# A change to a kernel

A Trainium2 kernel in raw Bass for eight cores. Each change is traced through the code before it is run; then its result is given, and at the end why.

## The inputs

From the reference program:

~~~python
D_MODEL = 1024
BATCH = 1
SEQ = 1024
DEPTH = 1
CHUNK = 64
WINDOW = 128
WIN_CHUNKS = WINDOW // CHUNK
HEAD_DIM = 64
N_Q_HEADS = 8
N_KV_HEADS = 2
Q_PER_KV = N_Q_HEADS // N_KV_HEADS
ATTN_WIDTH = N_Q_HEADS * HEAD_DIM
KV_WIDTH = N_KV_HEADS * HEAD_DIM
ROPE_THETA = 10000.0
CONV_WIDTH = D_MODEL // 2
CONV_K = 3
D_FF = 2816
FFN_RES = 0.5
ALPHA = (2.0 * DEPTH) ** 0.25
BETA = (8.0 * DEPTH) ** -0.25
LN_EPS = 1e-5
N_COND = 9
MAX_OFFSET = 1 << 14
SPLIT_Q = ATTN_WIDTH
SPLIT_K = SPLIT_Q + KV_WIDTH
SPLIT_V = SPLIT_K + KV_WIDTH
SPLIT_CB = SPLIT_V + CONV_WIDTH
SPLIT_CC = SPLIT_CB + CONV_WIDTH
SPLIT_CX = SPLIT_CC + CONV_WIDTH
SPLIT_GA = SPLIT_CX + D_MODEL
IN_WIDTH = SPLIT_GA + D_MODEL
kernel_name = "hybrid_swa_shortconv_macaron_encoder"
~~~

The reference program's inputs, by name, type and shape, before any split over the cores:

~~~text
x: float32 [1, 1024, 1024]
c: float32 [1, 1024]
positions: int32 [1, 1024]
w_cond: float32 [1, 1024, 9216]
b_cond: float32 [1, 9216]
ffn1_w1: float32 [1, 1024, 2816]
ffn1_w3: float32 [1, 1024, 2816]
ffn1_w2: float32 [1, 2816, 1024]
ln1_g: float32 [1, 1024]
ln1_b: float32 [1, 1024]
w_in: float32 [1, 1024, 4352]
attn_sinks: float32 [1, 8]
conv_w: float32 [1, 3, 512]
w_branch_attn: float32 [1, 512, 1024]
w_branch_conv: float32 [1, 512, 1024]
w_out: float32 [1, 1024, 1024]
ln2_g: float32 [1, 1024]
ln2_b: float32 [1, 1024]
ffn2_w1: float32 [1, 1024, 2816]
ffn2_w3: float32 [1, 1024, 2816]
ffn2_w2: float32 [1, 2816, 1024]
ln3_g: float32 [1, 1024]
ln3_b: float32 [1, 1024]
~~~

## The kernel

This version passes the check below. Parts that the changes do not touch are left out, as marked.

~~~python
from contextlib import ExitStack
import concourse.bass as bass
from concourse import mybir
import numpy as np
F32 = mybir.dt.float32
F32R = mybir.dt.float32r
I32 = mybir.dt.int32
ALU = mybir.AluOpType
ACT = mybir.ActivationFunctionType
AX = mybir.AxisListType
P = 128
CORES = 8
D = 1024
SEQ = 1024
TOK = SEQ // CORES
CHUNK = 64
HALO = CHUNK
KEYS = HALO + TOK
BAND = 2 * CHUNK
KD = D // P
D_FF = 2816
HEAD_DIM = 64
Q_HEADS = 8
KV_HEADS = 2
GROUP = Q_HEADS // KV_HEADS
ATTN_WIDTH = Q_HEADS * HEAD_DIM
CONV_WIDTH = D // 2
CONV_TILES = CONV_WIDTH // P
CONV_K = 3
N_COND = 9
ALPHA = 2.0 ** 0.25
FFN_RES = 0.5
LN_EPS = 1e-5
SCALE = HEAD_DIM ** -0.5
MASKED = -3.0e38
ROPE_THETA = 10000.0
ROPE_HALF = HEAD_DIM // 2
UNIT = 2048
NB = 512
RAW_SLOTS = 9
WARM_UP = 4
SPLIT_SLOTS = 4
AHEAD = 2
FF_CHUNKS = [NB] * (D_FF // NB) + [D_FF % NB]
N_CHUNKS = len(FF_CHUNKS)
TOGETHER = [2, 1]
def ffn_units(first, together):
    gate, up, down, at = [], [], [], first
    def take(chunk):
        nonlocal at
        n = D * FF_CHUNKS[chunk] // (P * UNIT)
        at += n
        return list(range(at - n, at))
    for j in range(N_CHUNKS):
        gate.append(take(j))
        up.append(take(j))
        if j == together - 1:
            units = list(range(first, at))
            for i in range(together):
                gate[i], up[i] = units[2 * i::2 * together], units[2 * i + 1::2 * together]
        if j == together:
            down += [take(i) for i in range(together)]
        elif j > together:
            down.append(take(j - 1))
    down.append(take(N_CHUNKS - 1))
    return gate, up, down, at
GATE1, UP1, DOWN1, at_ = ffn_units(0, TOGETHER[0])
FFN1_UNITS = at_
MIX_PARTS = [("q", 2), ("gate_b", 2), ("kv", 1), ("gate_c", 2), ("conv_x", 2), ("ma0", 2),
             ("ma1", 2), ("mc0", 2), ("mc1", 2), ("a0", 1), ("c0", 1), ("a1", 1), ("c1", 1),
             ("out", 4)]
MIX = {}
for name_, n_ in MIX_PARTS:
    MIX[name_] = list(range(at_, at_ + n_))
    at_ += n_
MIX_END = at_
GATE2, UP2, DOWN2, N_WEIGHTS = ffn_units(MIX_END, TOGETHER[1])
FFN = [(GATE1, UP1, DOWN1), (GATE2, UP2, DOWN2)]
PLAIN_PARTS = ["q", "gate_b", "ma0", "ma1", "mc0"]
PLAIN = {w for p in PLAIN_PARTS for w in MIX[p]} | {GATE2[0][0], UP2[0][0]}
TAIL = [N_WEIGHTS - 2, N_WEIGHTS - 1]
TAIL_PIECES = [(0, 0, 256), (0, 256, 512), (1, 0, 512), (0, 512, 768), (0, 768, 1024),
               (1, 512, 768), (1, 768, 1024)]
PLAIN |= set(TAIL)
SPLIT = [w for w in range(N_WEIGHTS) if w not in PLAIN]
SPLIT_NO = {w: i for i, w in enumerate(SPLIT)}
N_COND_UNITS = N_COND * KD // 2
def cond_blocks(c):
    if c < KD:
        return [(1, c), (0, c)]
    v, m = divmod(c - KD, KD // 2)
    return [(2 + v, 2 * m), (2 + v, 2 * m + 1)]
N_START = 4 * TOGETHER[0]
START = [("cond", 0), ("cond", 1), ("weight", 0), ("weight", 1), ("cond", 2), ("cond", 3),
         ("weight", 2), ("weight", 3), ("cond", 4), ("cond", 5), ("weight", 4), ("weight", 5),
         ("cond", 6), ("weight", 6), ("weight", 7), ("cond", 7)]
def stream_order():
    order, c = list(START), KD
    after = {}
    with_ffn = 14
    for i in range(with_ffn):
        after[N_START + 2 + i * (FFN1_UNITS - N_START - 2) // with_ffn] = 1
    for part, n in (("gate_c", 0), ("gate_c", 1), ("conv_x", 0), ("conv_x", 1), ("ma0", 0),
                    ("ma0", 1), ("ma1", 0), ("mc0", 0), ("mc1", 0), ("q", 1)):
        after[MIX[part][n]] = 1
    after[UP2[1][1]], after[UP2[3][1]], after[DOWN2[4][0]] = 1, 1, 2
    for w in range(N_START, N_WEIGHTS):
        order.append(("weight", w))
        for _ in range(after.get(w, 0)):
# ... lines 110 to 113 left out
STREAM = stream_order()
PLACE = {u: s for s, u in enumerate(STREAM)}
N_ROWS = 6
T_BCOND = 0
T_LN = T_BCOND + N_COND * KD
T_CONV = T_LN + N_ROWS * KD
T_SINK = T_CONV + CONV_K * CONV_TILES
T_INV = T_SINK + Q_HEADS
T_EPS = T_INV + ROPE_HALF
T_HASHALO = T_EPS + 1
T_MASK = T_HASHALO + 1
T_EYE = T_MASK + 1
T_ALL = T_EYE + P
TWO_PI = 2.0 * np.pi
# ... lines 128 to 130 left out
ROUND = float(1.5 * 2.0 ** 23)
PI_BELOW = float(np.nextafter(np.float32(np.pi), np.float32(0)))
Y = 4
YH = 6
Y_PARTS = [[(0, 512, Y), (512, 1024, Y + 1)], [(0, 512, Y), (512, 768, Y + 1), (768, 1024, 7)]]
GATE_BANK = [[0, 4] + [0] * (N_CHUNKS - 2), [2] * N_CHUNKS]
UP_BANK = [[2, 6] + [2] * (N_CHUNKS - 2), [3] * N_CHUNKS]
TURN_BANK = [UP_BANK[0], [6] * N_CHUNKS]
SCORE_BANK = [4, 6]
WARM_BANK = 6
ROW_BANK = [0, 2, 0, 2, 2, 0]
C_BANK, X_BANK, XH_BANK = 6, 4, 6
FIRST_TILES = [[(k, 0, part) for k in range(4) for part in range(2)]
# ... lines 144 to 148 left out
GATE_ROW_CHUNK = [4, N_CHUNKS - 1]
GROW_BANK = [0, 5, 0]
RESIDUAL_CHUNKS = [2, 3]
def encoder_block(nc, stream, c_row, x_t, x_main, x_halo, table, pos, out):
    with ExitStack() as ctx:
        def sem(name):
            return ctx.enter_context(nc.semaphore(name))
        at = [nc.sbuf_base + (-nc.sbuf_base) % 32]
        def place(name, shape, dt=F32, offset=None):
            size = 4 * int(np.prod(shape[1:]))
            size += (-size) % 32
            if offset is None:
                offset = at[0]
                at[0] += size
            t = nc.alloc_sbuf_tensor_at(name, shape, dt, offset=offset)
            return t, offset + size
        raw, _ = place("raw", [P, RAW_SLOTS, UNIT])
        w_hi, _ = place("w_hi", [P, SPLIT_SLOTS, UNIT], F32R)
        w_lo, _ = place("w_lo", [P, RAW_SLOTS, UNIT], F32R, nc.sbuf_base + (-nc.sbuf_base) % 32)
        h_a, _ = place("h_a", [P, KD, 2 * P], F32R)
        h_b, _ = place("h_b", [P, KD, P], F32R)
        h_full, _ = place("h_full", [P, KD, KEYS])
        silu_c, _ = place("silu_c", [P, D])
        xm, _ = place("xm", [P, D])
        pre, _ = place("pre", [P, D])
        ln_rows, _ = place("ln_rows", [P, N_ROWS, D])
        grow, _ = place("grow", [P, D])
        tab, _ = place("tab", [P, T_ALL])
        pos_i, _ = place("pos_i", [P, 2], I32)
        pos_f, _ = place("pos_f", [P, 2])
        mod, _ = place("mod", [P, N_COND, KD])
        base, _ = place("base", [P, 2, KD])
        coef0, _ = place("coef0", [P, 2, KD])
        coef, _ = place("coef", [P, 2, 2, KD])
        gcol, _ = place("gcol", [P, KD])
        gate_col, _ = place("gate_col", [P, 3, KD])
        stats, _ = place("stats", [P, 2, 6 * len(Y_PARTS[1])])
        mv, _ = place("mv", [P, 2, 2])
        std, _ = place("std", [P, 2, 1])
        rstd, _ = place("rstd", [P, 2, 1])
        ang, _ = place("ang", [P, 2, ROPE_HALF])
        turn, _ = place("turn", [P, 2, ROPE_HALF])
        turns, _ = place("turns", [P, 2, ROPE_HALF])
        cos_t, _ = place("cos_t", [P, 2, ROPE_HALF])
        sin_t, _ = place("sin_t", [P, 2, ROPE_HALF])
        nsin_t, _ = place("nsin_t", [P, 2, ROPE_HALF])
        soft, _ = place("soft", [P, 6, Q_HEADS])
        warm, _ = place("warm", [P, 1])
        ones, _ = place("ones", [P, P])
# ... lines 198 to 207 left out
        hi_start, _ = place("hi_start", [P, SPLIT_SLOTS, UNIT], F32R, ffn_end)
# ... lines 209 to 221 left out
        gc_at = o
        gate_c, o = place("gate_c", [P, CONV_WIDTH], F32, o)
        gc_s, o = place("gc_s", [HALO, CONV_WIDTH], F32, o)
        gch_at = o
# ... lines 226 to 229 left out
        gate_b, o = place("gate_b", [P, CONV_WIDTH], F32, o)
        u_t, o = place("u_t", [P, CONV_TILES, CONV_K - 1 + TOK], F32, o)
        c_t, o = place("c_t", [P, CONV_TILES, TOK], F32, o)
        cv_a, o = place("cv_a", [P, CONV_TILES, P], F32R, o)
        cv_b, o = place("cv_b", [P, CONV_TILES, P], F32R, o)
        at_a, o = place("at_a", [P, GROUP, P], F32R, o)
        at_b, o = place("at_b", [P, GROUP, P], F32R, o)
        sig_a, o = place("sig_a", [P, D], F32, o)
        late = o
        xh, o = place("xh", [HALO, D], F32, late)
        pre_h, o = place("pre_h", [HALO, D], F32, o)
        y_s, o = place("y_s", [HALO, D], F32, o)
        end = o
        prob, o = place("prob", [P, Q_HEADS, BAND], F32, late)
        prob_t, o = place("prob_t", [P, Q_HEADS, P], F32, o)
        mg_t, o = place("mg_t", [P, NB], F32, o)
        end = max(end, o)
        sig_c, _ = place("sig_c", [P, D], F32, t2_at)
        mg_a, _ = place("mg_a", [P, KD, P], F32R, gc_at)
        mg_b, _ = place("mg_b", [P, KD, P], F32R, gch_at)
        mg, _ = place("mg", [P, D], F32, late)
        g_t, o = place("g_t", [P, 2 * len(TAIL), P], F32, ffn_end)
        assert end <= nc.sbuf_usable_end, (end, nc.sbuf_usable_end)
        ps = ctx.enter_context(nc.psum_tensor("ps", [P, 8, NB], F32))
        def hi_tile(w):
            i = SPLIT_NO[w]
            if SPLIT_SLOTS <= i < N_START:
                return hi_start[:, i - SPLIT_SLOTS, :]
            return w_hi[:, i % SPLIT_SLOTS, :]
        eye = tab[:, T_EYE:T_EYE + P]
        eye_h = tab[0:HALO, T_EYE:T_EYE + HALO]
        has_halo = tab[:, T_HASHALO:T_HASHALO + 1]
        c_one = grow[0:1, :]
        xh_first = pre[0:HALO, :]
        raw_in = [sem(f"raw_in{i}") for i in range(RAW_SLOTS)]
        tab_in, c_in = sem("tab_in"), sem("c_in")
        xm_in, xh_in, pos_in = sem("xm_in"), sem("xh_in"), sem("pos_in")
        ones_made, c_spread, x_turned, xt_read, xh_kept = (
            sem("ones_made"), sem("c_spread"), sem("x_turned"), sem("xt_read"), sem("xh_kept"))
        tail_in = [sem(f"tail_in{i}") for i in range(len(TAIL_PIECES))]
        stored = sem("stored")
        hi_done, lo_done, cond_done, unit_mm = (sem("hi_done"), sem("lo_done"), sem("cond_done"),
                                                sem("unit_mm"))
        silu_c_done = sem("silu_c_done")
# ... lines 274 to 283 left out
        varh_done, stdh_done, xnh_done, xnh_turned = (sem("varh_done"), sem("stdh_done"),
                                                      sem("xnh_done"), sem("xnh_turned"))
        hh_made, hh_ready = sem("hh_made"), sem("hh_ready")
        angles_done, trig_done = sem("angles_done"), sem("trig_done")
        q_roped, k_roped, kh_roped, v_read, kv_moved, v_halo = (
            sem("q_roped"), sem("k_roped"), sem("kh_roped"), sem("v_read"), sem("kv_moved"),
            sem("v_halo"))
        qk_turned, qk_read, scores_mm, max_done, exp_done, sums_done, prob_done = (
            sem("qk_turned"), sem("qk_read"), sem("scores_mm"), sem("max_done"),
            sem("exp_done"), sem("sums_done"), sem("prob_done"))
        prob_turned, probt_read, av_mm, at_hi, at_ready = (
            sem("prob_turned"), sem("probt_read"), sem("av_mm"), sem("at_hi"), sem("at_ready"))
        gc_read, gc_moved, cx_moved, u_done, uh_done, gb_read = (
            sem("gc_read"), sem("gc_moved"), sem("cx_moved"), sem("u_done"), sem("uh_done"),
            sem("gb_read"))
        u_turned, ut_read, tap_done, conv_done, cv_hi, cv_ready = (
            sem("u_turned"), sem("ut_read"), sem("tap_done"), sem("conv_done"), sem("cv_hi"),
            sem("cv_ready"))
        sig_done, mg_done, mg_turned, mg_hi, mg_ready = (
            sem("sig_done"), sem("mg_done"), sem("mg_turned"), sem("mg_hi"), sem("mg_ready"))
        y_ready, out_part = sem("y_ready"), sem("out_part")
        dve_step = sem("dve_step")
        block = ctx.enter_context(nc.Block())
        @block.sync
        def _(sp):
            def slot_free(s):
                if s >= RAW_SLOTS:
                    kind, n = STREAM[s - RAW_SLOTS]
                    if kind == "weight":
                        sp.wait_ge(unit_mm, n + 1)
                    else:
                        sp.wait_ge(cond_done, 2 * n + 2)
            def load_unit(s):
                slot_free(s)
                sp.dma_start(raw[:, s % RAW_SLOTS, :], stream[s]).then_inc(raw_in[s % RAW_SLOTS], 16)
            sp.dma_start(c_one, c_row).then_inc(c_in, 16)
            sp.dma_start(tab[:, :], table).then_inc(tab_in, 16)
            for s in range(len(STREAM) - len(TAIL)):
                load_unit(s)
                if s == 0:
                    sp.dma_start(xm[:, :], x_main).then_inc(xm_in, 16)
                    sp.dma_start(xh_first, x_halo).then_inc(xh_in, 16)
            def tail_columns(t, lo, hi):
                return t.rearrange("p (t d) -> p t d", d=D)[:, :, lo:hi]
            for w in TAIL:
                slot_free(PLACE[("weight", w)])
            for piece, (i, lo, hi) in enumerate(TAIL_PIECES):
                s = PLACE[("weight", TAIL[i])]
                sp.dma_start(tail_columns(raw[:, s % RAW_SLOTS, :], lo, hi),
                             tail_columns(stream[s], lo, hi)).then_inc(tail_in[piece], 16)
            for n in range(2):
                cols = slice(n * NB, (n + 1) * NB)
                sp.wait_ge(y_ready, n + 1)
                sp.dma_start(out[:, cols], xm[:, cols]).then_inc(stored, 16)
            sp.wait_ge(stored, 32)
        @block.tensor
        def _(pe):
            def products(dst, a, b, hi, lo, first, last):
                pe.matmul(dst, a, hi, start=first, stop=False)
                pe.matmul(dst, b, hi, start=False, stop=False)
                return pe.matmul(dst, a, lo, start=False, stop=last)
            def halo_products(dst, a, hi, lo, first, last):
                pe.matmul(dst, a, hi, start=first, stop=False)
                return pe.matmul(dst, a, lo, start=False, stop=last)
            def split_parts(w, cols):
                return (hi_tile(w)[:, cols],
                        w_lo[:, PLACE[("weight", w)] % RAW_SLOTS, cols])
            def plain_tile(w, kk, bank, k):
                s = PLACE[("weight", w)]
                slot = s % RAW_SLOTS
                if kk == 0:
                    pe.wait_ge(raw_in[slot], 16 * (s // RAW_SLOTS + 1))
                mm = pe.matmul(ps[:, bank, :], h_full[:, k, 0:P],
                               raw[:, slot, kk * NB:(kk + 1) * NB], start=(k == 0),
                               stop=(k == KD - 1))
                if kk == UNIT // NB - 1:
                    mm.then_inc(unit_mm, 1)
            def unit_tile(units, i, kk, bank, width, a, b, halo):
                w, depth = units[i], UNIT // width
                k = i * depth + kk
                if kk == 0:
                    pe.wait_ge(lo_done, SPLIT_NO[w] + 1)
                first, last = k == 0, k == len(units) * depth - 1
                hi, lo = split_parts(w, slice(kk * width, (kk + 1) * width))
                mm = products(ps[:, bank, 0:width], a[:, k, 0:P], b[:, k, :], hi, lo, first, last)
                if halo is not None:
                    mm = halo_products(ps[:, halo, 0:width], a[:, k, P:2 * P], hi, lo, first, last)
                if kk == depth - 1:
                    mm.then_inc(unit_mm, 1)
            def project(units, bank, width, a=h_a, b=h_b, halo=None, between=None):
                for i in range(len(units)):
                    for kk in range(UNIT // width):
                        unit_tile(units, i, kk, bank, width, a, b, halo)
                    if i == 0 and between is not None:
                        between()
            def project_plain(units, bank, ready=None):
                depth = UNIT // NB
                for i, w in enumerate(units):
                    for kk in range(depth):
                        if ready is not None:
                            ready(i * depth + kk)
                        plain_tile(w, kk, bank, i * depth + kk)
            def project_own(units, bank):
                for i, w in enumerate(units):
                    for kk in range(UNIT // NB):
                        if w in PLAIN:
                            plain_tile(w, kk, bank, i * (UNIT // NB) + kk)
                        else:
                            unit_tile(units, i, kk, bank, NB, h_a, h_b, None)
            def turn_g(f, j):
                pe.wait_ge(g_done, f * N_CHUNKS + j + 1)
                if f == 0:
                    pe.wait_ge(gh_done, j + 1)
                for t in range(FF_CHUNKS[j] // P):
                    cols = slice(t * P, (t + 1) * P)
                    mm = pe.transpose(ps[:, TURN_BANK[f][j], cols], g[:, cols], eye)
                if f == 0:
                    for t in range(FF_CHUNKS[j] // P):
                        mm = pe.transpose(ps[:, TURN_BANK[f][j] + 1, t * HALO:(t + 1) * HALO],
                                          g_h[:, t * P:(t + 1) * P], eye_h)
                mm.then_inc(g_turned, 1)
            def down_unit(f, j, i, own=True, halo=True):
                w = FFN[f][2][j][i]
                pe.wait_ge(g_ready, f * N_CHUNKS + j + 1)
                pe.wait_ge(lo_done, SPLIT_NO[w] + 1)
                final = w == FFN[f][2][-1][-1]
                for n, (c0, c1, bank) in enumerate(Y_PARTS[f]):
# ... lines 411 to 424 left out
            def tail_piece(piece):
                i, lo, hi = TAIL_PIECES[piece]
                s = PLACE[("weight", TAIL[i])]
                c0, bank = next((c0, bank) for c0, c1, bank in Y_PARTS[1] if c0 <= lo < c1)
                pe.wait_ge(g_ready, 2 * N_CHUNKS - 1 + i)
                pe.wait_ge(tail_in[piece], 16)
                for t in range(2):
                    mm = pe.matmul(ps[:, bank, lo - c0:hi - c0], g_t[:, 2 * i + t, :],
                                   raw[:, s % RAW_SLOTS, t * D + lo:t * D + hi],
                                   start=False, stop=(i == 1 and t == 1))
                return mm
            def last_downs():
                tail_piece(0)
                tail_piece(1)
                tail_piece(2).then_inc(y_half, 1)
                gate_half_row(1)
                tail_piece(3)
                tail_piece(4)
                tail_piece(5).then_inc(y_half, 1)
                tail_piece(6).then_inc(y_half, 1)
            def row(bank, col):
                for k in range(KD):
                    mm = pe.transpose(ps[:, bank + k // 4, (k % 4) * P:(k % 4 + 1) * P],
                                      col[:, k:k + 1].broadcast_to([P, P]), eye)
                return mm
            def gate_row(i):
                pe.wait_ge(gate_made, i + 1)
                row(GROW_BANK[i], gate_col[:, i, :]).then_inc(grow_mm, 1)
            def gate_half_row(n):
                pe.wait_ge(gate_made, 3 + n)
                for k in range(4):
                    mm = pe.transpose(ps[:, GROW_BANK[2] + n, k * P:(k + 1) * P],
                                      gate_col[:, 2, 4 * n + k:4 * n + k + 1].broadcast_to([P, P]),
                                      eye)
                mm.then_inc(grow_mm, 1)
            def ln_row(r):
                row(ROW_BANK[r], tab[:, T_LN + r * KD:T_LN + (r + 1) * KD]).then_inc(rows_mm, 1)
            def ffn(f, ready):
                gate, up, down = FFN[f]
                done, first = f * N_CHUNKS, TOGETHER[f]
                def halo(bank):
                    return bank + 1 if f == 0 else None
# ... lines 467 to 474 left out
                for j in range(first, N_CHUNKS):
                    last = j - 1 if j > first else 0
                    pe.wait_ge(silu_done, done + last + 1)
                    if f == 0:
                        pe.wait_ge(gate_sum, last + 1)
                        if j == GATE_ROW_CHUNK[f] + 1:
                            pe.wait_ge(grow_ready, 1)
# ... lines 482 to 484 left out
                    if j == first == 2:
                        turn_g(f, 1)
                    pe.wait_ge(g_done, done + last + 1)
                    if f == 0:
                        pe.wait_ge(g_ready, last + 1)
                    bank = UP_BANK[f][j]
                    project(up[j], bank, FF_CHUNKS[j], halo=halo(bank))
# ... lines 492 to 518 left out
            def keep_warm(times):
                for _ in range(times):
                    pe.matmul(ps[:, WARM_BANK, :], eye, silu_c[:, 0:NB], start=True, stop=True)
            def turn_norm(i):
                pe.wait_ge(xn_done, i + 1)
                for k in range(KD):
                    mm = pe.transpose(ps[:, k // 4, (k % 4) * P:(k % 4 + 1) * P],
                                      pre[:, k * P:(k + 1) * P], eye)
                    if k % 4 == 3:
                        mm.then_inc(xn_turned, 1)
# ... lines 529 to 620 left out
            mm.then_inc(av_mm, 1)
            project_own(MIX["mc1"], 4)
            gate_row(1)
            pe.wait_ge(sig_done, 2)
            pe.wait_ge(at_ready, 1)
            project(MIX["a0"], 7, NB, at_a, at_b)
            pe.wait_ge(cv_ready, 1)
            project(MIX["c0"], 1, NB, cv_a, cv_b)
            project(MIX["a1"], 2, NB, at_a, at_b)
            def turn_merged(n, bank):
                pe.wait_ge(mg_done, n + 1)
                for i in range(4):
                    k = 4 * n + i
                    mm = pe.transpose(ps[:, bank, i * P:(i + 1) * P], mg[:, k * P:(k + 1) * P], eye)
                mm.then_inc(mg_turned, 1)
            def out_unit(i):
                kh, n = divmod(i, 2)
                w = MIX["out"][i]
                pe.wait_ge(mg_ready, kh + 1)
                pe.wait_ge(lo_done, SPLIT_NO[w] + 1)
                for c0, c1, bank in Y_PARTS[1][:1] if n == 0 else Y_PARTS[1][1:]:
                    for kk in range(4):
                        hi, lo = split_parts(w, slice(kk * NB + c0 % NB, kk * NB + c0 % NB + c1 - c0))
                        mm = products(ps[:, bank, 0:c1 - c0], mg_a[:, 4 * kh + kk, :],
                                      mg_b[:, 4 * kh + kk, :], hi, lo, kh == 0 and kk == 0,
                                      kh == 1 and kk == 3)
                    if i == 3 and c1 < D:
                        mm.then_inc(out_part, 1)
                mm.then_inc(unit_mm, 1)
            pe.wait_ge(sig_done, 3)
            turn_merged(0, 0)
            project(MIX["c1"], 3, NB, cv_a, cv_b)
            pe.wait_ge(sig_done, 4)
            pe.wait_ge(grow_ready, 2)
            out_unit(0)
            turn_merged(1, 6)
            out_unit(1)
            out_unit(2)
            out_unit(3)
            keep_warm(3)
            turn_norm(1)
            ready = {**{k: (h_made, 2 * KD + k + 1) for k in range(KD // 2)},
                     **{k: (h_ready, KD + KD // 2 + k // 2 + 1) for k in range(KD // 2, KD)}}
            ffn(1, lambda k: pe.wait_ge(*ready[k]))
        @block.scalar
        def _(act):
            split = 0
            def highs(upto):
                nonlocal split
                while split < len(SPLIT) and SPLIT[split] < upto:
                    s = PLACE[("weight", SPLIT[split])]
                    act.wait_ge(raw_in[s % RAW_SLOTS], 16 * (s // RAW_SLOTS + 1))
                    if split >= N_START:
                        before = split - (SPLIT_SLOTS if split >= N_START + SPLIT_SLOTS else N_START)
                        act.wait_ge(unit_mm, SPLIT[before] + 1)
                    act.activation(hi_tile(SPLIT[split]), raw[:, s % RAW_SLOTS, :], ACT.Copy)\
                        .then_inc(hi_done, 1)
                    split += 1
            def copy(dst, src):
                return act.activation(dst, src, ACT.Copy)
            def read_g(f, j):
                n, b = FF_CHUNKS[j] // P, TURN_BANK[f][j]
# ... lines 683 to 692 left out
                if f == 0:
                    hi = copy(g_a[:, j % 2, 0:n, P:P + HALO],
                              ps[:, b + 1, 0:n * HALO].rearrange("p (t c) -> p t c", c=HALO))
                hi.then_inc(g_hi, 1)
            def silu_gate(f, j):
                done, n, b = f * N_CHUNKS + j, FF_CHUNKS[j], GATE_BANK[f][j]
                act.wait_ge(unit_mm, FFN[f][0][j][-1] + 1)
                if done:
                    act.wait_ge(g_done, done)
                act.activation(sil[:, 0:n], ps[:, b, 0:n], ACT.Silu).then_inc(silu_done, 1)
                if f == 0:
                    if j:
                        act.wait_ge(silu_h_done, j)
                    copy(gate_h[:, 0:n], ps[HALO:P, b + 1, 0:n]).then_inc(gate_moved, 1)
            def silu_halo(j):
                n = FF_CHUNKS[j]
                act.wait_ge(gate_sum, j + 1)
                if j:
                    act.wait_ge(gh_done, j)
                act.activation(sil_h[:, 0:n], gate_h[:, 0:n], ACT.Silu).then_inc(silu_h_done, 1)
                act.wait_ge(unit_mm, UP1[j][-1] + 1)
                copy(up_h[:, 0:n], ps[HALO:P, UP_BANK[0][j] + 1, 0:n]).then_inc(up_moved, 1)
            def read_gate_row(i):
                act.wait_ge(grow_mm, i + 1)
                b = GROW_BANK[i]
                copy(grow[:, :].rearrange("p (b n) -> p b n", b=2), ps[:, b:b + 2, :])\
                    .then_inc(grow_ready, 1)
            def read_half_row(n):
                act.wait_ge(grow_mm, 3 + n)
                copy(grow[:, n * NB:(n + 1) * NB], ps[:, GROW_BANK[2] + n, :]).then_inc(grow_ready, 1)
            def ffn(f):
                gate, up, down = FFN[f]
# ... lines 725 to 757 left out
                highs(down[-1][-1] + 1 + AHEAD)
            def root(i, rows, var, done, std_sem):
                act.wait_ge(var, done)
                act.activation(std[rows, i, :], mv[rows, i, 1:2], ACT.Sqrt, bias=tab[rows, T_EPS:T_EPS + 1])\
                    .then_inc(std_sem, 1)
            def load_root_table():
                act.activation(warm[:, :], tab[:, T_EPS:T_EPS + 1], ACT.Sqrt)
            def modulate(i):
                act.wait_ge(coef_done, KD + i + 1)
                for k in range(KD):
                    act.wait_ge(xn_turned, 2 * i + k // 4 + 1)
                    act.activation(h_full[:, k, 0:P], ps[:, k // 4, (k % 4) * P:(k % 4 + 1) * P],
                                   ACT.Identity, bias=coef[:, i, 1, k:k + 1],
                                   scale=coef[:, i, 0, k:k + 1]).then_inc(h_made, 1)
# ... lines 772 to 775 left out
            def read_row(r):
                act.wait_ge(rows_mm, r + 1)
                b = ROW_BANK[r]
                copy(ln_rows[:, r, :].rearrange("p (b n) -> p b n", b=2), ps[:, b:b + 2, :])\
                    .then_inc(rows_read, 1)
            def first_input(k):
                act.wait_ge(coef_done, k + 1)
                act.activation(h_full[:, k, :], h_full[:, k, :], ACT.Identity,
                               bias=coef0[:, 0, k:k + 1], scale=coef0[:, 1, k:k + 1])\
                    .then_inc(h_made, 1)
                act.wait_ge(h_made, k + 1)
                copy(h_a[:, k, 0:KEYS], h_full[:, k, :]).then_inc(h_hi, 1)
            read_row(0)
            read_row(1)
# ... lines 790 to 820 left out
            act.wait_ge(unit_mm, MIX["gate_b"][-1] + 1)
            copy(gate_b[:, :], ps[:, 0, :]).then_inc(gb_read, 1)
            highs(MIX["kv"][-1] + 1 + AHEAD)
            act.wait_ge(unit_mm, MIX["kv"][-1] + 1)
            copy(kv_s[:, :], ps[HALO:P, 6, 0:2 * P]).then_inc(kv_moved, 1)
            act.wait_ge(k_roped, 1)
            copy(v_m[:, :], ps[:, 4, P:2 * P])
            copy(v_band[HALO:P, :], ps[0:CHUNK, 4, P:2 * P]).then_inc(v_read, 1)
            highs(MIX["gate_c"][-1] + 1 + AHEAD)
            act.wait_ge(unit_mm, MIX["gate_c"][-1] + 1)
            copy(gc_s[:, :], ps[HALO:P, 7, :]).then_inc(gc_moved, 1)
            copy(gate_c[:, :], ps[:, 5, :]).then_inc(gc_read, 1)
            act.wait_ge(qk_turned, 1)
            copy(q_t[:, :, :], ps[:, 1, :].rearrange("p (j t) -> p j t", j=GROUP))
            copy(k_t[:, HALO:KEYS], ps[:, 2, 0:P])
            copy(k_t[:, 0:HALO], ps[:, 2, P:P + HALO]).then_inc(qk_read, 1)
            highs(MIX["conv_x"][-1] + 1 + AHEAD)
            act.wait_ge(unit_mm, MIX["conv_x"][-1] + 1)
            copy(cx_s[:, :], ps[HALO:P, 0, :]).then_inc(cx_moved, 1)
            act.wait_ge(max_done, 1)
            for h in range(Q_HEADS):
# ... lines 842 to 858 left out
            scaled.then_inc(prob_done, 1)
            def sigmoid(dst, n, part, bank):
                act.wait_ge(unit_mm, MIX[part][-1] + 1)
                act.activation(dst[:, n * NB:(n + 1) * NB], ps[:, bank, :], ACT.Sigmoid)\
                    .then_inc(sig_done, 1)
            sigmoid(sig_a, 0, "ma0", 1)
            highs(MIX["mc0"][0] + 1)
            act.wait_ge(conv_done, 1)
            copy(cv_a[:, :, :], c_t[:, :, :]).then_inc(cv_hi, 1)
            act.wait_ge(prob_turned, 1)
            copy(prob_t[:, :, :].rearrange("p (b h) t -> p b (h t)", b=2), ps[:, 5:7, :])\
                .then_inc(probt_read, 1)
            sigmoid(sig_a, 1, "ma1", 7)
            highs(MIX["c0"][-1] + 1)
            act.wait_ge(av_mm, 1)
            copy(at_a[:, :, :], ps[:, 3, :].rearrange("p (j t) -> p j t", j=GROUP))\
                .then_inc(at_hi, 1)
            highs(MIX["a1"][-1] + 1)
            sigmoid(sig_c, 0, "mc0", 0)
            highs(MIX["c1"][-1] + 1)
            sigmoid(sig_c, 1, "mc1", 4)
            load_root_table()
            read_gate_row(1)
            def read_merged(n, bank):
                act.wait_ge(mg_turned, n + 1)
                copy(mg_a[:, 4 * n:4 * n + 4, :], ps[:, bank, :].rearrange("p (i t) -> p i t", i=4))\
                    .then_inc(mg_hi, 1)
            highs(MIX["a1"][-1] + 1 + AHEAD)
            read_merged(0, 0)
            highs(MIX["out"][0] + 1 + AHEAD)
            read_merged(1, 6)
            highs(MIX["out"][-1] + 1 + AHEAD)
            root(0, slice(0, P), var_done, 2, std_done)
            modulate(1)
            ffn(1)
            read_half_row(1)
            root(0, slice(0, P), var_done, 3, std_done)
        @block.gpsimd
        def _(pool):
            pool.memset(ones[0:1, :], 1.0).then_inc(ones_made, 1)
            pool.wait_ge(xh_in, 16)
            pool.wait_ge(unit_mm, N_START)
            pool.tensor_copy(xh[:, :], xh_first).then_inc(xh_kept, 1)
        @block.vector
        def _(dve):
            at_unit = len(START)
            step = 0
            def mark(ins):
                nonlocal step
                ins.then_inc(dve_step, 1)
                step += 1
                return step
            def after(n):
                dve.wait_ge(dve_step, n)
            def cond_unit(c):
                s = PLACE[("cond", c)]
                slot = s % RAW_SLOTS
                dve.wait_ge(raw_in[slot], 16 * (s // RAW_SLOTS + 1))
                for n, (v, k) in enumerate(cond_blocks(c)):
                    row = raw[:, slot, n * D:(n + 1) * D]
                    dve.scalar_tensor_tensor(out=row, in0=row, scalar=1.0, in1=silu_c[:, :],
                                             op0=ALU.mult, op1=ALU.mult,
                                             accum_out=mod[:, v, k:k + 1]).then_inc(cond_done, 1)
            def first_coef(k):
                dve.wait_ge(cond_done, 2 * k + 2)
                dve.tensor_tensor(coef0[:, :, k:k + 1], mod[:, 0:2, k:k + 1], base[:, :, k:k + 1],
                                  ALU.add).then_inc(coef_done, 1)
            def low(w):
                i, slot = SPLIT_NO[w], PLACE[("weight", w)] % RAW_SLOTS
                dve.wait_ge(hi_done, i + 1)
                dve.tensor_tensor(w_lo[:, slot, :], raw[:, slot, :],
                                  hi_tile(w).bitcast(F32), ALU.subtract)\
                    .then_inc(lo_done, 1)
            def lows(upto):
                nonlocal at_unit
                end = max([PLACE[("weight", w)] for w in range(min(upto, N_WEIGHTS))]) + 1
                while at_unit < end:
                    kind, n = STREAM[at_unit]
                    at_unit += 1
                    if kind == "cond":
                        cond_unit(n)
                    elif n in SPLIT_NO:
                        low(n)
            def split_first(k):
                dve.wait_ge(h_hi, k + 1)
                dve.tensor_tensor(h_b[:, k, :], h_full[:, k, 0:P], h_a[:, k, 0:P].bitcast(F32),
                                  ALU.subtract)
                dve.tensor_tensor(h_a[:, k, P + HALO:2 * P], h_full[:, k, P:KEYS],
                                  h_a[:, k, P:P + HALO].bitcast(F32), ALU.subtract)\
                    .then_inc(h_ready, 1)
            def sum_gate(j):
                n = FF_CHUNKS[j]
                dve.wait_ge(gate_moved, j + 1)
                dve.tensor_tensor(gate_h[:, 0:n], ps[0:HALO, GATE_BANK[0][j] + 1, 0:n], gate_h[:, 0:n],
                                  ALU.add).then_inc(gate_sum, 1)
            def gated(f, j):
                n, done = FF_CHUNKS[j], f * N_CHUNKS + j
                dve.wait_ge(silu_done, done + 1)
                dve.wait_ge(unit_mm, FFN[f][1][j][-1] + 1)
                if done:
                    dve.wait_ge(g_turned, done)
                dve.tensor_tensor(g[:, 0:n], sil[:, 0:n], ps[:, UP_BANK[f][j], 0:n], ALU.mult)\
                    .then_inc(g_done, 1)
# ... lines 962 to 969 left out
            def split_g(f, j):
# ... lines 971 to 977 left out
                if f == 0:
                    lo = dve.tensor_tensor(
                        g_a[:, s, 0:n, P + HALO:2 * P],
                        ps[:, b + 1, 0:n * HALO].rearrange("p (t c) -> p t c", c=HALO),
                        g_a[:, s, 0:n, P:P + HALO].bitcast(F32), ALU.subtract)
                lo.then_inc(g_ready, 1)
            def gate_column(i, factor, first=0, end=KD):
                v = (2, 5, 8)[i]
                dve.wait_ge(cond_done, v * KD + end)
                n = mark(dve.tensor_tensor(gate_col[:, i, first:end], mod[:, v, first:end],
                                           tab[:, T_BCOND + v * KD + first:T_BCOND + v * KD + end],
                                           ALU.add))
                after(n)
                dve.tensor_scalar(gate_col[:, i, first:end], gate_col[:, i, first:end], factor, None,
                                  ALU.mult).then_inc(gate_made, 1)
            def norm_coefs(i, blocks):
                sc, sh = (4, 3) if i == 0 else (7, 6)
                gain = tab[:, T_LN + 2 * i * KD:T_LN + (2 * i + 1) * KD]
                bias = tab[:, T_LN + (2 * i + 1) * KD:T_LN + (2 * i + 2) * KD]
                dve.wait_ge(cond_done, blocks)
                col = lambda v: tab[:, T_BCOND + v * KD:T_BCOND + (v + 1) * KD]
                n = mark(dve.tensor_tensor(gcol[:, :], mod[:, sc, :], col(sc), ALU.add))
                m = mark(dve.tensor_tensor(mod[:, sh, :], mod[:, sh, :], col(sh), ALU.add))
                after(n)
                n = mark(dve.tensor_scalar(gcol[:, :], gcol[:, :], 1.0, None, ALU.add))
                after(n)
                dve.tensor_tensor(coef[:, i, 0, :], gcol[:, :], gain, ALU.mult)
                n = mark(dve.tensor_tensor(coef[:, i, 1, :], gcol[:, :], bias, ALU.mult))
                after(n)
                dve.tensor_tensor(coef[:, i, 1, :], coef[:, i, 1, :], mod[:, sh, :], ALU.add)\
                    .then_inc(coef_done, 1)
# ... lines 1009 to 1044 left out
            def angles():
# ... lines 1046 to 1052 left out
                for quarter, dst in ((0.25, turn), (0.0, ang)):
# ... lines 1054 to 1074 left out
                    else:
                        last.then_inc(angles_done, 1)
            def norm_sums(parts):
                for n, (lo, hi, bank, gate, ready, count) in enumerate(parts):
                    cols = slice(lo, hi)
                    dve.wait_ge(grow_ready, gate)
                    dve.wait_ge(ready, count)
                    m = mark(dve.tensor_tensor(pre[:, cols], ps[:, bank, 0:hi - lo],
                                               grow[:, cols], ALU.mult))
                    after(m)
                    m = mark(dve.scalar_tensor_tensor(out=pre[:, cols], in0=xm[:, cols], scalar=ALPHA,
                                                      in1=pre[:, cols], op0=ALU.mult, op1=ALU.add))
                    after(m)
                    m = mark(dve.bn_stats(stats[:, 0, 6 * n:6 * n + 6], pre[:, cols]))
                after(m)
                dve.bn_aggr(mv[:, 0, :], stats[:, 0, 0:6 * len(parts)]).then_inc(var_done, 1)
            def norm_apply(i):
                dve.wait_ge(std_done, i + 1)
                m = mark(dve.reciprocal(rstd[:, 0, :], std[:, 0, :]))
                after(m)
                dve.tensor_scalar(pre[:, :], pre[:, :], mv[:, 0, 0:1], rstd[:, 0, :], ALU.subtract,
                                  ALU.mult).then_inc(xn_done, 1)
            def split_norm(i):
                for n in range(KD // 2):
                    ks = slice(2 * n, 2 * n + 2)
                    dve.wait_ge(h_made, KD * (i + 1) + 2 * n + 2)
                    m = mark(dve.tensor_copy(h_a[:, ks, 0:P], h_full[:, ks, 0:P]))
                    after(m)
                    dve.tensor_tensor(h_b[:, ks, :], h_full[:, ks, 0:P], h_a[:, ks, 0:P].bitcast(F32),
                                      ALU.subtract).then_inc(h_ready, 1)
            def residual(i, cols=slice(0, D)):
                dve.wait_ge(xn_done, i + 1)
                dve.wait_ge(rows_read, 2 * i + 2)
                m = mark(dve.tensor_tensor(xm[:, cols], pre[:, cols], ln_rows[:, 2 * i, cols],
                                           ALU.mult))
                after(m)
                mark(dve.tensor_tensor(xm[:, cols], xm[:, cols], ln_rows[:, 2 * i + 1, cols], ALU.add))
            def rope(src, dst, rows, t, heads, done):
                n = rows.stop
                halves = src.rearrange("p (h s d) -> p h s d", h=heads, s=2)
                a = t1[rows, 0:heads * HEAD_DIM].rearrange("p (h d) -> p h d", d=ROPE_HALF)
                b = t2[rows, 0:heads * HEAD_DIM].rearrange("p (h s d) -> p h s d", h=heads, s=2)
                def over(table, times):
                    return table[rows, t, :].unsqueeze(1).broadcast_to([n, times, ROPE_HALF])
# ... lines 1119 to 1124 left out
                dve.tensor_tensor(dst, t1[rows, 0:heads * HEAD_DIM], t2[rows, 0:heads * HEAD_DIM],
                                  ALU.add).then_inc(done, 1)
            dve.wait_ge(tab_in, 16)
            dve.tensor_copy(base[:, 0, :], tab[:, T_BCOND:T_BCOND + KD])
# ... lines 1129 to 1170 left out
            dve.tensor_scalar(pre_h[:, :], pre_h[:, :], mv[own, 1, 0:1], rstd[own, 1, :],
                              ALU.subtract, ALU.mult).then_inc(xnh_done, 1)
            split_norm(0)
            dve.wait_ge(unit_mm, MIX["q"][-1] + 1)
# ... lines 1175 to 1177 left out
            dve.tensor_tensor(h_a[:, :, P + HALO:2 * P], h_full[:, :, P:KEYS],
                              h_a[:, :, P:P + HALO].bitcast(F32), ALU.subtract).then_inc(hh_ready, 1)
            lows(MIX["gate_c"][0] + 1)
            rope(ps[:, 3, :], q_r[:, :], slice(0, P), 0, Q_HEADS, q_roped)
# ... lines 1182 to 1237 left out
            dve.wait_ge(cv_hi, 1)
            dve.tensor_tensor(cv_b[:, :, :], c_t[:, :, :], cv_a[:, :, :].bitcast(F32), ALU.subtract)\
                .then_inc(cv_ready, 1)
            gate_column(1, 1.0)
            residual(0)
            lows(MIX["c0"][-1] + 1)
            dve.wait_ge(at_hi, 1)
            dve.tensor_tensor(at_b[:, :, :], ps[:, 3, :].rearrange("p (j t) -> p j t", j=GROUP),
                              at_a[:, :, :].bitcast(F32), ALU.subtract).then_inc(at_ready, 1)
            def merge(n, a, a_bank, c, c_bank):
                cols = slice(n * NB, (n + 1) * NB)
                dve.wait_ge(sig_done, 3 + n)
                dve.wait_ge(unit_mm, MIX[a][-1] + 1)
                dve.tensor_tensor(mg[:, cols], sig_a[:, cols], ps[:, a_bank, :], ALU.mult)
                dve.wait_ge(unit_mm, MIX[c][-1] + 1)
                m = mark(dve.tensor_tensor(mg_t[:, :], sig_c[:, cols], ps[:, c_bank, :], ALU.mult))
                after(m)
                dve.tensor_tensor(mg[:, cols], mg[:, cols], mg_t[:, :], ALU.add).then_inc(mg_done, 1)
            def split_merged(n, bank):
                dve.wait_ge(mg_hi, n + 1)
                dve.tensor_tensor(mg_b[:, 4 * n:4 * n + 4, :],
                                  ps[:, bank, :].rearrange("p (i t) -> p i t", i=4),
                                  mg_a[:, 4 * n:4 * n + 4, :].bitcast(F32), ALU.subtract).then_inc(mg_ready, 1)
            lows(MIX["c1"][-1] + 1)
            merge(0, "a0", 7, "c0", 1)
            lows(MIX["out"][0] + 1)
            split_merged(0, 0)
            merge(1, "a1", 2, "c1", 3)
            lows(MIX["out"][1] + 1)
            split_merged(1, 6)
            norm_coefs(1, 64)
            lows(MIX["out"][-1] + 1 + AHEAD)
            norm_sums([(*part, 2, *ready) for part, ready in
                       zip(Y_PARTS[1], ((unit_mm, MIX["out"][2] + 1), (out_part, 1),
                                        (unit_mm, MIX["out"][3] + 1)))])
            norm_apply(1)
            split_norm(1)
            ffn(1)
            norm_sums([(lo, hi, bank, 3 + lo // NB, y_half, 3 + n)
                       for n, (lo, hi, bank) in enumerate(Y_PARTS[1])])
            dve.wait_ge(var_done, 3)
            for cols in halves:
                dve.scalar_tensor_tensor(out=pre[:, cols], in0=pre[:, cols], scalar=mv[:, 0, 0:1],
                                         in1=ln_rows[:, 4, cols], op0=ALU.subtract, op1=ALU.mult)
            dve.wait_ge(std_done, 3)
            m = mark(dve.reciprocal(rstd[:, 0, :], std[:, 0, :]))
            after(m)
            for cols in halves:
                dve.scalar_tensor_tensor(out=xm[:, cols], in0=pre[:, cols], scalar=rstd[:, 0, :],
                                         in1=ln_rows[:, 5, cols], op0=ALU.mult, op1=ALU.add)\
                    .then_inc(y_ready, 1)
def tiles(w, width):
    depth = UNIT // width
    w = w.reshape(-1, depth, P, w.shape[1] // width, width)
    return w.transpose(3, 0, 2, 1, 4).reshape(w.shape[3], -1, P, UNIT)
def ffn_weights(w1, w3, w2, together):
    whole = NB * (D_FF // NB)
    def chunks(w):
        return list(tiles(w[:, :whole], NB)) + list(tiles(w[:, whole:], D_FF - whole))
# ... lines 1297 to 1320 left out
def kernel(**inputs):
# ... lines 1322 to 1336 left out
    def columns(v):
        return v.reshape(-1, P).T
# ... lines 1339 to 1342 left out
    for core in range(CORES):
# ... lines 1344 to 1346 left out
        table = np.concatenate(
            [columns(w["b_cond"])] + [columns(w[n]) for n in ("ln1_g", "ln1_b", "ln2_g", "ln2_b",
                                                                "ln3_g", "ln3_b")]
            + [columns(w["conv_w"]), np.tile(w["attn_sinks"], (P, 1)), np.tile(freq, (P, 1)),
# ... lines 1351 to 1361 left out
    args = [nc.dram_tensor(n, v.shape, mybir.dt.from_np(v.dtype), kind="ExternalInput").ap()
            for n, v in in_maps[0].items()]
    out = nc.dram_tensor("out", (TOK, D), F32, kind="ExternalOutput").ap()
# ... lines 1365 to 1368 left out
~~~

## The check

Each version is built for the chip and then run in the instruction-level simulator with its race detector on. The run must end, and the outputs must be finite and agree with the reference within bounds. A version can fail by a data race, a semaphore race, a deadlock, NaN or inf, wrong values, a read of memory that it has not written, or a refusal by the build. The simulator fills memory that was never written with NaN and refuses most reads of bytes that still belong to an earlier tile. The race detector takes semaphore waits and drains, with what follows from them, as order. Queue order serves between TensorE's matmuls and transposes, except in the row-tile case below; on another engine it does not order a compute instruction's write after an earlier compute instruction's read, whatever the distance. It also counts as data races, when nothing orders them, two engines on one PSUM bank and 32-partition quadrant, reads included; two matmuls from different row tiles of one tiling mode into one bank and quadrant; and two Pool instructions in which different Q7 cores both read or both write the same 16 partitions, the cores being counted from each operand's start partition. A wait on an engine's compute instruction covers its earlier compute instructions. Most reads of SBUF or PSUM bytes last written under another tensor's name are refused, padding included.

## Change 1, to the kernel above

~~~diff
--- before.py
+++ after.py
@@ -76,12 +76,13 @@
 MIX_END = at_
 GATE2, UP2, DOWN2, N_WEIGHTS = ffn_units(MIX_END, TOGETHER[1])
 FFN = [(GATE1, UP1, DOWN1), (GATE2, UP2, DOWN2)]
+N_OUT_SPLIT = 3
 PLAIN_PARTS = ["q", "gate_b", "ma0", "ma1", "mc0"]
 PLAIN = {w for p in PLAIN_PARTS for w in MIX[p]} | {GATE2[0][0], UP2[0][0]}
 TAIL = [N_WEIGHTS - 2, N_WEIGHTS - 1]
 TAIL_PIECES = [(0, 0, 256), (0, 256, 512), (1, 0, 512), (0, 512, 768), (0, 768, 1024),
                (1, 512, 768), (1, 768, 1024)]
-PLAIN |= set(TAIL)
+PLAIN |= set(TAIL) | set(MIX["out"][N_OUT_SPLIT:])
 SPLIT = [w for w in range(N_WEIGHTS) if w not in PLAIN]
 SPLIT_NO = {w: i for i, w in enumerate(SPLIT)}
 N_COND_UNITS = N_COND * KD // 2
@@ -246,7 +247,9 @@
         end = max(end, o)
         sig_c, _ = place("sig_c", [P, D], F32, t2_at)
         mg_a, _ = place("mg_a", [P, KD, P], F32R, gc_at)
-        mg_b, _ = place("mg_b", [P, KD, P], F32R, gch_at)
+        mg_b, o = place("mg_b", [P, KD, P], F32R, gch_at)
+        merged_t, o = place("merged_t", [P, KD // 2, P], F32, o)
+        assert o <= late
         mg, _ = place("mg", [P, D], F32, late)
         g_t, o = place("g_t", [P, 2 * len(TAIL), P], F32, ffn_end)
         assert end <= nc.sbuf_usable_end, (end, nc.sbuf_usable_end)
@@ -299,8 +302,9 @@
         u_turned, ut_read, tap_done, conv_done, cv_hi, cv_ready = (
             sem("u_turned"), sem("ut_read"), sem("tap_done"), sem("conv_done"), sem("cv_hi"),
             sem("cv_ready"))
-        sig_done, mg_done, mg_turned, mg_hi, mg_ready = (
-            sem("sig_done"), sem("mg_done"), sem("mg_turned"), sem("mg_hi"), sem("mg_ready"))
+        sig_done, mg_done, mg_turned, mg_hi, mg_ready, mg_copied = (
+            sem("sig_done"), sem("mg_done"), sem("mg_turned"), sem("mg_hi"), sem("mg_ready"),
+            sem("mg_copied"))
         y_ready, out_part = sem("y_ready"), sem("out_part")
         dve_step = sem("dve_step")
         block = ctx.enter_context(nc.Block())
@@ -636,14 +640,24 @@
             def out_unit(i):
                 kh, n = divmod(i, 2)
                 w = MIX["out"][i]
-                pe.wait_ge(mg_ready, kh + 1)
-                pe.wait_ge(lo_done, SPLIT_NO[w] + 1)
+                s = PLACE[("weight", w)]
+                slot = s % RAW_SLOTS
+                if w in PLAIN:
+                    pe.wait_ge(mg_copied, 1)
+                    pe.wait_ge(raw_in[slot], 16 * (s // RAW_SLOTS + 1))
+                else:
+                    pe.wait_ge(mg_ready, kh + 1)
+                    pe.wait_ge(lo_done, SPLIT_NO[w] + 1)
                 for c0, c1, bank in Y_PARTS[1][:1] if n == 0 else Y_PARTS[1][1:]:
                     for kk in range(4):
-                        hi, lo = split_parts(w, slice(kk * NB + c0 % NB, kk * NB + c0 % NB + c1 - c0))
-                        mm = products(ps[:, bank, 0:c1 - c0], mg_a[:, 4 * kh + kk, :],
-                                      mg_b[:, 4 * kh + kk, :], hi, lo, kh == 0 and kk == 0,
-                                      kh == 1 and kk == 3)
+                        cols = slice(kk * NB + c0 % NB, kk * NB + c0 % NB + c1 - c0)
+                        first, last = kh == 0 and kk == 0, kh == 1 and kk == 3
+                        if w in PLAIN:
+                            mm = pe.matmul(ps[:, bank, 0:c1 - c0], merged_t[:, kk, :],
+                                           raw[:, slot, cols], start=first, stop=last)
+                        else:
+                            mm = products(ps[:, bank, 0:c1 - c0], mg_a[:, 4 * kh + kk, :],
+                                          mg_b[:, 4 * kh + kk, :], *split_parts(w, cols), first, last)
                     if i == 3 and c1 < D:
                         mm.then_inc(out_part, 1)
                 mm.then_inc(unit_mm, 1)
@@ -657,6 +671,8 @@
             out_unit(1)
             out_unit(2)
             out_unit(3)
+            pe.wait_ge(mg_copied, 1)
+            pe.wait_ge(mg_ready, 2)
             keep_warm(3)
             turn_norm(1)
             ready = {**{k: (h_made, 2 * KD + k + 1) for k in range(KD // 2)},
@@ -887,6 +903,8 @@
             read_merged(0, 0)
             highs(MIX["out"][0] + 1 + AHEAD)
             read_merged(1, 6)
+            copy(merged_t[:, :, :], ps[:, 6, :].rearrange("p (i t) -> p i t", i=4))\
+                .then_inc(mg_copied, 1)
             highs(MIX["out"][-1] + 1 + AHEAD)
             root(0, slice(0, P), var_done, 2, std_done)
             modulate(1)
~~~

### Trace

1. The hunks in order.
 - Constants: `N_OUT_SPLIT = 3`, and `PLAIN |= set(TAIL) | set(MIX["out"][N_OUT_SPLIT:])`. This moves weight unit out[3] from SPLIT to PLAIN, so SPLIT_NO of later units drops by one.
 - Layout: a new `merged_t` [P, 4, 128] F32 directly after `mg_b`, with `assert o <= late`.
 - Semaphore `mg_copied` is added.
 - `out_unit`: plain units wait on `mg_copied` and `raw_in`, then run one fp32 matmul per `kk` into banks 5 and 7.
 - TensorE: `mg_copied >= 1` and `mg_ready >= 2` before `keep_warm(3)`, which writes bank 6.
 - ScalarE: a second copy of bank 6 into `merged_t`, after `read_merged(1, 6)`.

2. Unit numbering. `MIX["out"]` has four units, so `[3:]` is out[3] alone. Let M = MIX_END. With TOGETHER[1] = 1, the first four units of the second FFN are M..M+3, with `gate[0]` = [M, M+2] and `up[0]` = [M+1, M+3]. M and M+1 were already plain. SPLIT therefore runs ..., a0, c0, a1, c1, out0, out1, out2, M+2, M+3, ...
 Does the `highs` slot rotation still hold? `hi_tile` uses `i % 4`, and `act.wait_ge(unit_mm, SPLIT[before] + 1)` uses `before = split - 4` on the same list. M+2 takes the slot of c1 and waits for c1; M+3 takes the slot of out0 and waits for out0. Both come earlier on TensorE than any unit that needs the new tile. The first eight split units belong to the first FFN and do not move.

3. `lows(MIX["out"][-1] + 1 + AHEAD)` covers units below M+2. For out[3], `elif n in SPLIT_NO: low(n)` is now false, so VectorE does not overwrite the raw slot through `w_lo`, which lies at the same offset. TensorE then reads `raw[:, slot, cols]` as the DMA left it, under the name raw, behind `raw_in[slot]` at 16 * (s // 9 + 1). The slot is refilled only after `unit_mm` reaches out[3] + 1, which `mm.then_inc(unit_mm, 1)` still gives once, in unit order. Nothing is lost there.

4. Matmul shapes. For i = 3, `divmod(3, 2)` gives kh = 1, n = 1, so the parts are (512, 768, bank 5) and (768, 1024, bank 7). For bank 5 the columns are kk*512 + 0..256; for bank 7 they are kk*512 + 256..512. kk = 0 has `first` False, kk = 3 has `last` True. The group was opened in both banks by out_unit(1) with kh = 0, kk = 0. `merged_t[:, kk, :]` is [128, 128] fp32 and raw is fp32, the operand pair of `plain_tile`. It stands for k = 4 + kk, and `turn_merged(1, 6)` puts k = 4..7 into bank 6. Values and indices agree. `out_part` still rises after bank 5 and `unit_mm` after bank 7.

5. Space and aliases of `merged_t`. It is 4*128*4 = 2048 bytes per partition at gch_at + 4096, ending at gch_at + 6144. Lines 226 to 229 are left out; call their bytes X >= 0. After them come gate_b (2048), u_t (4*130*4 = 2080) and c_t (2048), so cv_a begins at gch_at + X + 6176. The new tile ends below cv_a, and `late` is higher still, so the assert holds whatever X is.
 Are old readers of those bytes finished? The ScalarE write follows `act.wait_ge(mg_turned, 2)`. The transposes behind it waited for `mg_done` 2, which VectorE raises after the conv work and after its read of c_t into cv_b. A wait on an engine's compute instruction covers its earlier compute instructions, so old VectorE and TensorE accesses are ordered. The new write is under the name `merged_t`, before TensorE's read, which waits for `mg_copied`. That closes.
 Later FFN buffers might lie on these bytes; their placement is left out, but the second FFN on ScalarE comes after `root(0, slice(0, P), var_done, 2, std_done)`, and VectorE raises that only after `unit_mm` of out[3].

6. Deadlock? ScalarE's new copy has no wait of its own. It runs once `read_merged(1, 6)` is issued, which needs `turn_merged(1, 6)`, issued on TensorE after out_unit(0). out_unit(0) needs `mg_ready` 1 and the low part of out0, both produced earlier on VectorE. `mg_copied` 1 and `mg_ready` 2 are both reached before keep_warm's waits need anything further. No cycle appears.

7. Bank 6 readers. ScalarE issues, in a row:
 `copy(mg_a[:, 4 * n:4 * n + 4, :], ps[:, bank, :]...).then_inc(mg_hi, 1)` with n = 1, bank = 6; then
 `copy(merged_t[:, :, :], ps[:, 6, :]...).then_inc(mg_copied, 1)`.
 VectorE runs `split_merged(1, 6)`: `dve.wait_ge(mg_hi, 2)` and then a `tensor_tensor` whose in0 is `ps[:, 6, :]`, all 128 partitions.
 Can the second copy and this subtraction be in bank 6 at once? mg_hi is 2 after the first copy completes, not the second. From that moment the VectorE read is free to start, and ScalarE has the second copy next in its queue.

8. Looking for an order from either side.
 - ScalarE before VectorE: VectorE would have to wait on `mg_copied` or a later ScalarE instruction before the subtraction. `mg_copied` is waited on only by TensorE. The `lows(MIX["out"][1] + 1)` before `split_merged(1, 6)` needs `hi_done` of units up to out1; those were made by `highs(MIX["out"][0] + 1 + AHEAD)`, which ends with out2 and stands before `read_merged(1, 6)`. That gives no order against the second copy.
 - VectorE before ScalarE: ScalarE would have to wait on `mg_ready` or some later VectorE semaphore before the second copy. There is no wait between the two copies, and `mg_turned` 2 rests only on `mg_done` 2, raised before the subtraction.
 So nothing orders the two reads in either direction. Both cover all four quadrants of bank 6. The Trainium skill's PSUM page says that a ScalarE read and a VectorE read of one bank and quadrant at the same time collide, reads against reads included, and that colliding reads mostly return wrong data. The check counts such a pair as a data race.

9. The remaining bank 6 access: `keep_warm(3)` writes bank 6 after `mg_copied >= 1` and `mg_ready >= 2`, so TensorE is ordered behind both readers. out_unit(2) and out_unit(3) write banks 4, 5 and 7 only. In the first half, `read_merged(0, 0)` has no second reader, and VectorE follows it through `mg_hi` 1, so bank 0 is clean.

10. Weighing. Numbering, indices, operands, space and semaphore counts come out consistent. The single fault is the unordered pair in step 8. It follows from the wait graph and so does not depend on a lucky schedule; timing also makes overlap likely, since both instructions become ready when the first copy ends. No build refusal or hang on the printed lines comes ahead of it. The forecast is a data race on PSUM bank 6 between the `merged_t` copy on ScalarE and `split_merged(1, 6)` on VectorE.

Verdict before the run: it fails with a data race (chance of passing: 4 in 100).

### Result

The version failed with a data race.

~~~text
PsumBankConflict: PSUM bank conflict (core 0): DVE READ(ps) and the earlier Activation READ(ps) both use PSUM bank 6, partitions 0-31, and nothing orders them: the earlier instruction is Activation instruction #177 and engine DVE is only synchronized with Activation instructions through #176.
Prior Instruction I-2713 : ACT Activation out=[dt.float32@merged_t_125_set:[[512, 128], [1, 512]]] in=[dt.float32@ps_set+3072:[[4096, 128], [1, 512]], 0, 1, 0] func=ActivationFunctionType.Copy  update:S[mg_copied]++1
Current Instruction I-3375 : DVE TensorTensor wait:S[mg_hi]>=2 out=[dt.float32r@mg_b_124_set+512:[[1024, 128], [1, 512]]] in=[dt.float32@ps_set+3072:[[4096, 128], [1, 512]], dt.float32@mg_a_123_set+512:[[1024, 128], [1, 512]]] op=AluOpType.subtract  update:S[mg_ready]++1
~~~

## Trying a fix

Step 8 found this pair: the earlier Activation #177 is the `merged_t` copy, and DVE's `S[mg_hi]>=2` covers only #176. VectorE's bank 6 read must wait for `mg_copied`; waiting there leaves ScalarE's queue free of a new wait.

~~~diff
--- before.py
+++ after.py
@@ -1283,4 +1283,5 @@
             merge(1, "a1", 2, "c1", 3)
             lows(MIX["out"][1] + 1)
+            dve.wait_ge(mg_copied, 1)
             split_merged(1, 6)
             norm_coefs(1, 64)
~~~

`mg_copied` reaches 1 only when the second copy completes, so the subtraction follows both ScalarE reads. That copy waits for nothing VectorE does later, so no cycle forms, and the count is raised once. TensorE still waits for both readers before `keep_warm(3)`. The remaining risk is a second fault hidden behind this one, such as old readers of the bytes of `merged_t` in left-out lines; the waits through `mg_done` and `mg_turned` make that unlikely. Chance of passing: 92 in 100.

The patched version passed the check.

The run confirms that `dve.wait_ge(mg_copied, 1)` supplies the missing order, and shows no second fault; the patched version was not run on a chip. The patch cures the fault and keeps the whole change. It gives up the start of VectorE's subtraction beside the second copy. In place of the new wait, `act.wait_ge(mg_ready, 2)` between the two copies would order the pair the other way and hold ScalarE's queue there; that version was not run. Both waits together would deadlock, since each reader would wait for the other.

## Why change 1 failed

The rule that decides the case is the one in the check and on the Trainium skill's PSUM page: two engines on one bank and quadrant need an order, even read against read. Before the change ScalarE read this half once, in `read_merged(1, 6)`, and VectorE's wait stood behind that read. On a chip, two reads that overlap raise the collision error and mostly return wrong data; how often they would overlap here was not measured.

The trace in hindsight. The forecast of the trace was right. Steps 7 and 8 decided it.

Step 8 is false in "`mg_turned` 2 rests only on `mg_done` 2": TensorE issues `out_unit(0)` before `turn_merged(1, 6)`, so its waits on `mg_ready` 1 and `lo_done` stand behind it too. All precede the subtraction, so the conclusion holds. The step is also inexact where it says that `highs(MIX["out"][0] + 1 + AHEAD)` made the units up to out1: the high part of out0 is already made by `highs(MIX["a1"][-1] + 1 + AHEAD)`. Both calls stand before the second copy, so this gives no order against it either.

Step 10 is unsupported in "both instructions become ready when the first copy ends": between `merge(1, "a1", 2, "c1", 3)` and `split_merged(1, 6)` VectorE also runs `lows(MIX["out"][1] + 1)`, which includes a 2048-column subtraction for out[1].

Step 5 rests partly on left-out lines, for the later FFN buffers. The patched version passed with `merged_t` at the same place.

To carry over. When a change adds a second reader of a PSUM bank on one engine, check that every other engine's access to the same quadrants of that bank is ordered before or after the new read, by a direct wait or by a chain of waits through other engines; a wait on the first reader alone does not cover the second.
